# A change to a kernel

A Trainium2 kernel in Tile. Each change is traced through the code before it is run; then its result is given, and at the end why.

## The inputs

From the reference program:

~~~python
D_MODEL = 1024
BATCH = 1
SEQ = 512
DEPTH = 1
N_HEADS_A = 8
HEAD_DIM = 64
WIDTH_A = N_HEADS_A * HEAD_DIM
KV_RANK = 128
IDX_HEADS = 8
IDX_DIM = 64
TOPK_MAX = 256
N_HEADS_B = 8
WIDTH_B = N_HEADS_B * HEAD_DIM
BLOCK_Q = 128
N_BUCKETS = 32
MAX_EXACT = N_BUCKETS // 2
MAX_DISTANCE = 128
ATTN_SCALE = HEAD_DIM ** -0.5
IDX_SCALE = (IDX_HEADS ** -0.5) * (IDX_DIM ** -0.5)
N_GROUPS = 4
EXPERTS_PER_GROUP = 8
N_EXPERTS = N_GROUPS * EXPERTS_PER_GROUP
D_EXPERT = 256
TOP_K_INNER = 2
PLE_DIM = 256
EPS = 1e-6
_COLS = [
    ("q_a", WIDTH_A),
    ("c_kv", KV_RANK),
    ("q_idx", IDX_HEADS * IDX_DIM),
    ("k_idx", IDX_DIM),
    ("w_idx", IDX_HEADS),
    ("qkv_b", 3 * WIDTH_B),
    ("gate_a", D_MODEL),
    ("gate_b", D_MODEL),
]
IN_COLS = sum(c for _, c in _COLS)
kernel_name = "hybrid_dsa_stickbreak_hmoe_block"
_drawn_inputs = setup_inputs
def setup_inputs(seed: int = 0) -> dict:
    key = jax.random.key(seed)
    ks = jax.random.split(key, 24)
    f32 = jnp.float32
    def nrm(k, shape, fan_in):
        return jax.random.normal(k, shape, f32) * (fan_in ** -0.5)
    def gain(k, shape):
        return 1.0 + 0.05 * jax.random.normal(k, shape, f32)
    return {
        "x": jax.random.normal(ks[0], (BATCH, SEQ, D_MODEL), f32),
        "p": jax.random.normal(ks[1], (DEPTH, BATCH, SEQ, PLE_DIM), f32),
        "attn_norm": gain(ks[2], (DEPTH, D_MODEL)),
        "w_in": nrm(ks[3], (DEPTH, D_MODEL, IN_COLS), D_MODEL),
        "kv_norm": gain(ks[4], (DEPTH, KV_RANK)),
        "w_uk": nrm(ks[5], (DEPTH, N_HEADS_A, KV_RANK, HEAD_DIM), KV_RANK),
        "w_uv": nrm(ks[6], (DEPTH, N_HEADS_A, KV_RANK, HEAD_DIM), KV_RANK),
        "rel_bias": 0.5 * jax.random.normal(ks[7], (N_BUCKETS, N_HEADS_A), f32),
        "w_branch_a": nrm(ks[8], (DEPTH, WIDTH_A, D_MODEL), WIDTH_A),
        "w_branch_b": nrm(ks[9], (DEPTH, WIDTH_B, D_MODEL), WIDTH_B),
        "w_out": nrm(ks[10], (DEPTH, D_MODEL, D_MODEL), D_MODEL),
        "ffn_norm": gain(ks[11], (DEPTH, D_MODEL)),
        "w_r1": nrm(ks[12], (DEPTH, D_MODEL, N_GROUPS), D_MODEL),
        "b_r1": 0.01 * jax.random.normal(ks[13], (DEPTH, N_GROUPS), f32),
        "w_r2": nrm(ks[14], (DEPTH, N_GROUPS, D_MODEL, EXPERTS_PER_GROUP), D_MODEL),
        "b_r2": 0.01 * jax.random.normal(ks[15], (DEPTH, N_GROUPS, EXPERTS_PER_GROUP), f32),
        "w_gate": nrm(ks[16], (DEPTH, N_EXPERTS, D_MODEL, D_EXPERT), D_MODEL),
        "w_up": nrm(ks[17], (DEPTH, N_EXPERTS, D_MODEL, D_EXPERT), D_MODEL),
        "w_down": nrm(ks[18], (DEPTH, N_EXPERTS, D_EXPERT, D_MODEL), D_EXPERT),
        "ple_norm": gain(ks[19], (DEPTH, D_MODEL)),
        "w_ple_gate": nrm(ks[20], (DEPTH, D_MODEL, D_MODEL), D_MODEL),
        "w_ple": nrm(ks[21], (DEPTH, PLE_DIM, D_MODEL), PLE_DIM),
        "final_norm": gain(ks[22], (D_MODEL,)),
    }
def setup_inputs(seed=0):
    import zlib
    import numpy as np
    out = dict(_drawn_inputs(seed))
    spreads = {}
    factors = {'kv_norm': 3.131, 'b_r1': 8.0, 'b_r2': 6.96, 'ple_norm': 18.36}
    for name, (base, spread) in spreads.items():
        noise = np.random.default_rng([zlib.crc32(name.encode()), seed]).standard_normal(out[name].shape)
        drawn = base * np.exp(spread * noise) if base else spread * noise
        out[name] = jnp.asarray(drawn.astype(out[name].dtype))
    for name, factor in factors.items():
        out[name] = (out[name] * factor).astype(out[name].dtype)
    return out
~~~

## The kernel

This version passes the check below. Parts that the changes do not touch are left out, as marked.

~~~python
import math
from contextlib import ExitStack
import numpy as np
import concourse.bass as bass
import concourse.tile as tile
from concourse import mybir
from concourse._compat import with_exitstack
F32 = mybir.dt.float32
F32R = mybir.dt.float32r
I32 = mybir.dt.int32
AF = mybir.ActivationFunctionType
ALU = mybir.AluOpType
AX = mybir.AxisListType
PSUM = bass.MemoryType.PSUM
DRAM = bass.MemoryType.DRAM
PAR = dict(DEPTH=3, WPG=13, LP=8, PT=11, LA=1, T5S=0, T5L=2, ENG=('PE',), TMP=18, TMH=6, WRAW=3, RND=[3, 3, 3, 3, 4], TURN=2, ZF=[3, 6, 10, 14, 18, 22, 25, 29], SD=3, UA=17, NORM='dve', EV='mix', SL2='dve')
P = 128
S = 512
D = 1024
NT = S // P
KD = D // P
H = 8
# ... lines 23 to 28 stand in the diff
C_QA, C_CKV, C_QI, C_KI, C_WI = 0, 512, 640, 1152, 1216
C_QB, C_KB, C_VB, C_GA = 1224, 1736, 2248, 2760
def host_consts():
    c = np.zeros((P, 1280), np.float32)
    i = np.arange(P)
    c[:, 0:128] = np.eye(P)
    c[:, 128:256] = -(i[:, None] >= i[None, :]).astype(np.float32)
    c[:, 256:384] = (i[:, None] < i[None, :]).astype(np.float32)
    c[:, 384:896] = np.arange(512)[None, :]
    d = np.maximum(255 - np.arange(384), 0)
    big = 16 + np.floor(np.log(np.maximum(d, 1) / 16.0) / math.log(8.0) * 16 + 1e-9).astype(np.int64)
    bucket = np.where(d < 16, d, np.minimum(big, 31))
    c[:32, 896:1280] = (np.arange(32)[:, None] == bucket[None, :])
    return c
@with_exitstack
def hybrid_layer_kernel(ctx: ExitStack, tc: tile.TileContext, x, p, attn_norm, w_in, kv_norm, w_uk, w_uv,
                        rel_bias, w_branch_a, w_branch_b, w_out, ffn_norm, w_r1, b_r1, w_r2, b_r2,
                        w_gate, w_up, w_down, ple_norm, w_ple_gate, w_ple, final_norm, cst, out, dbg=None):
    nc = tc.nc
    dbg = dbg or {}
# ... lines 49 to 55 stand in the diff
        turn[key] += 1
        return bank(first + turn[key] % n, name)
    def pj(name):
        return rotate("pj", 0, 2, name)
    def at(name):
        return rotate("at", 2, 5, name)
    def aa(name):
        return rotate("aa", 5, 2, name)
    def ov(name):
        return bank(7, name)
    def mm3(o, lhs, rhs, first=True, last=True):
        nc.tensor.matmul(o, lhs[0], rhs[0], start=first, stop=False)
        nc.tensor.matmul(o, lhs[0], rhs[1], start=False, stop=False)
        nc.tensor.matmul(o, lhs[1], rhs[0], start=False, stop=last)
    V = nc.vector
    def pin(made):
        traced = list(nc.cur_bb.bb.instructions)
        at_ = next(i for i in reversed(range(len(traced))) if traced[i] is made.ins)
        prev = next((i for i in reversed(traced[:at_]) if i.engine == made.ins.engine
                     and not isinstance(i, mybir.InstRegisterMove)), None)
        if prev is not None:
            tc.add_manual_dep(made.ins, prev.name,
                              mybir.DependencyInfo(mybir.DependencyClass.NoSync, mybir.DependencyReason.DATA))
        return made
    nc.scalar.preload_act_table_set("natural_log_exp_and_others")
    xin = tc.alloc_tile_pool(name="xin", bufs=4, side="right")
    xs = []
    for t in range(NT):
        xt = xin.tile([P, D], F32, name="xt")
        nc.sync.dma_start(xt, x[0, t * P:(t + 1) * P, :])
        xs.append(xt)
    cst_sb = cp.tile([P, 640], F32, name="cst_sb")
    nc.scalar.dma_start(cst_sb[:, 0:128], cst[:, 0:128])
    norms = cp.tile([32, P], F32, name="norms")
# ... lines 90 to 96 left out
    iota_f = cst_sb[:, 128:256]
    relb = cp.tile([32, H], F32, name="relb")
    negones = cp.tile([P, P], F32R, name="negones")
    V.memset(negones.bitcast(F32), -1.0)
    mhalf = cp.tile([P, 1], F32, name="mhalf")
    V.memset(mhalf, -0.5)
    gains = cp.tile([P, 32], F32, name="gains")
    negtri, strict_r, ones_r = [cp.tile([P, P], F32R, name=n) for n in ("negtri", "strict_r", "ones_r")]
    V.memset(ones_r.bitcast(F32), 1.0)
    def rstd_of(ss, dst, n, hold=lambda made: made):
        hold(V.tensor_scalar(dst, ss, 1.0 / n, EPS, op0=ALU.mult, op1=ALU.add))
        hold(nc.gpsimd.tensor_tensor(dst, dst, mhalf.to_broadcast([P, dst.shape[1]]), op=ALU.pow))
    def split(hi, lo, raw, on="act", gain=None, hold=lambda made: made):
        if on == "pool":
            hold(nc.gpsimd.tensor_scalar(hi, raw, 1.0 if gain is None else gain, 1.0, op0=ALU.mult, op1=ALU.mult))
# ... lines 112 to 115 left out
        else:
            hold(V.scalar_tensor_tensor(lo, raw, gain, hi.bitcast(F32), op0=ALU.mult, op1=ALU.subtract))
    res = tc.alloc_tile_pool(name="res", bufs=1, reuse_waits="tile")
    prj = tc.alloc_tile_pool(name="prj", bufs=1, reuse_waits="tile")
    wpool = tc.alloc_tile_pool(name="wpool", bufs=1, reuse_waits="tile")
# ... lines 121 to 130 left out
    for f in FILLS:
# ... lines 132 to 134 left out
        elif kind == "uv":
            plan[f] = [(j * S, (j + 1) * S, dict(k=H), src[0].rearrange("h c d -> c h d"))
                       for j, src in enumerate((w_uk, w_uv))]
# ... lines 138 to 140 left out
    for c in range(4):
        for b, src in ((1, w_branch_b), (0, w_branch_a)):
            plan["br", b, c] = [(0, 1024, dict(k=4), src[0, :, c * 256:(c + 1) * 256].rearrange("(k p) c -> p k c", p=P))]
    for nh in range(2):
# ... lines 145 to 151 left out
    def w_load():
# ... lines 153 to 155 left out
        for lo_, hi_, kw, src in plan[key]:
            nc.sync.dma_start(raw[:, lo_:hi_].rearrange("p (k c) -> p k c", **kw), src)
        w_raw[key] = raw
    def w_split():
# ... lines 160 to 171 left out
        split(hi[:, :n], lo[:, :n], raw[:, :n], on="pool", **(dict(hold=pin) if w_pos[1] <= 2 else {}))
# ... lines 173 to 182 left out
    gp_ = bank(1, "gains_ps")
    nc.tensor.transpose(gp_[:, :32], norms, ident[:32, :32])
    ss = cp.tile([P, 4], F32, name="ss1")
    for t in range(NT):
        xt = xs[t]
        junk = xin.tile([P, D], F32, tag="junk", name="junk", bufs=1)
        nc.scalar.activation(junk, xt, AF.Square, accum_out=ss[:, t:t + 1])
        rstd_of(ss[:, t:t + 1], ss[:, t:t + 1], D, pin)
        pin(V.tensor_scalar(xt, xt, ss[:, t:t + 1], None, op0=ALU.mult))
    pin(V.tensor_copy(gains, gp_[:, :32]))
# ... lines 193 to 196 left out
    kp = pj("kidx_ps")
    tps = [bank(b, "xT_ps") for b in (2, 3, 4, 5, 6, 7, 0)]
# ... lines 199 to 204 left out
    def split_x(k):
        turn_x(NT - 1, k)
        split(hT[0][:, k, :], hT[1][:, k, :], tps[k], gain=gains[:, k:k + 1], hold=pin)
    def key_index(k):
        mm3(kp[:72], [w[:, k, :] for w in wki], [a[:, k, :] for a in hT], first=k == 0, last=k == KD - 1)
# ... lines 210 to 215 left out
    tps.append(bank(2, "xT_ps"))
# ... lines 217 to 221 left out
    xin.release()
    def proj_fm(key, dst, t0=0):
        w = take(key)
        for k in range(KD):
            mm3(dst[:, t0:], (w[0][:, k, :], w[1][:, k, :]), (hT[0][:, k, t0:], hT[1][:, k, t0:]),
                first=k == 0, last=k == KD - 1)
    att = tc.alloc_tile_pool(name="att", bufs=1)
# ... lines 229 to 235 left out
    def stack_q(src, r0, t0=0):
        q = att.tile([P, S], F32R, tag="qs", bufs=4, name="qs")
        o0 = 64 - r0
        nc.scalar.activation(q[r0:r0 + 64, t0:], src[r0:r0 + 64, t0:], AF.Copy)
        V.tensor_sub(q[o0:o0 + 64, t0:], src[r0:r0 + 64, t0:], q[r0:r0 + 64, t0:].bitcast(F32))
        return q
    def stack_k(src, r0):
        k = att.tile([P, 2, S], F32R, tag="ks", bufs=3, name="ks")
        o0 = 64 - r0
        nc.scalar.activation(k[r0:r0 + 64, 0], src[r0:r0 + 64], AF.Copy)
        nc.scalar.activation(k[o0:o0 + 64, 0], src[r0:r0 + 64], AF.Copy)
        V.tensor_sub(k[r0:r0 + 64, 1], src[r0:r0 + 64], k[r0:r0 + 64, 0].bitcast(F32))
        V.tensor_sub(k[o0:o0 + 64, 1], src[r0:r0 + 64], k[r0:r0 + 64, 0].bitcast(F32))
# ... lines 249 to 254 left out
    nc.scalar.activation(strict_r, tri[:, 128:256], AF.Copy)
# ... lines 256 to 260 left out
    def idx_proj(c):
        qp = pj("qidx_ps")
        proj_fm(("qi", c), qp, P)
        return [stack_q(qp, 64 * hh, P) for hh in range(2)]
    def idx_score(c, qs):
        for hh in range(2):
            h = 2 * c + hh
            for qb in range(1, 4):
                n = (qb + 1) * P
                sp = at("idx_ps")
# ... lines 271 to 274 left out
                if h == 0:
                    V.tensor_scalar(work[qb], r[:, :n], widx[:, qb, h:h + 1], None, op0=ALU.mult)
                else:
                    V.scalar_tensor_tensor(work[qb], r[:, :n], widx[:, qb, h:h + 1], work[qb],
                                           op0=ALU.mult, op1=ALU.add)
    late = {}
    def f_t5():
        rv = pj("rv_ps")
# ... lines 283 to 285 left out
        rv_d = late["rv_d"] = dr.tile([H, P * 384], F32, name="rv_d")
        nc.sync.dma_start(rv_d.rearrange("h (r m) -> h r m", m=384),
                          rvs[:H, None, :384].to_broadcast([H, P, 384]))
    def f_t5_load():
        rv_d = late["rv_d"]
        t5 = late["t5"] = att.tile([P, H, 256], F32, name="t5")
        nc.sync.dma_start(t5, bass.AP(tensor=rv_d.tensor, offset=rv_d.offset + 127,
                                      ap=[[383, P], [P * 384, H], [1, 256]]))
    def index_weights():
        wp = pj("widx_ps")
        for t in range(NT):
            nc.tensor.transpose(wp[:, t * H:(t + 1) * H], widxT[64:72, t * P:(t + 1) * P], ident[64:72, 64:72])
        V.tensor_scalar(widx.rearrange("p t h -> p (t h)"), wp[:, :NT * H], (H ** -0.5) * (HD ** -0.5), None, op0=ALU.mult)
# ... lines 299 to 306 left out
    nc.gpsimd.affine_select(work[0], work[0], pattern=[[-1, P]], compare_op=ALU.is_ge, fill=NEG, base=0,
                            channel_multiplier=1)
    def topk_rounds():
        for qb in range(1, 4):
            w = work[qb]
            d = w[:, qb * P:(qb + 1) * P]
            pin(nc.gpsimd.affine_select(
                d, d, pattern=[[-1, P]], compare_op=ALU.is_ge, fill=MASKED, base=0, channel_multiplier=1))
            for i in range(N_SEL // 8):
                top8 = att.tile([P, 8], F32, tag="top8", name="top8", bufs=2)
                pin(V.max(top8, w))
                V.match_replace(w, top8, w, TAKEN)
                if i == N_SEL // 8 - 1:
                    V.tensor_scalar(w, w, -3.3e38, NEG, op0=ALU.is_gt, op1=ALU.mult)
# ... lines 321 to 326 left out
    def fill(f):
        kind, i = f
        if kind in ("kb", "qb", "qa"):
            tag, sc = ("kpl", 1.0) if kind == "kb" else ("qpl", HD ** -0.5)
            pp = pj(kind + "_ps")
# ... lines 332 to 335 left out
        elif kind == "v":
            c, kh = i // 2, i % 2
            if i == 0:
                late["vb"] = att.tile([P, NT, S], F32, tag="v", bufs=2, name="vb")
            if kh == 0:
                late["vp"] = [pj("v_ps") for _ in range(2)]
            vp, vb = late["vp"], late["vb"]
            w = take(f, 4)
            for t in range(NT):
                o = vp[t // 2][:, (t % 2) * 256:(t % 2 + 1) * 256]
                for k in range(4):
                    hk = [a[:, 4 * kh + k, t * P:(t + 1) * P] for a in hT]
                    s_, l_ = kh == 0 and k == 0 and t % 2 == 0, kh == 1 and k == 3 and t % 2 == 1
                    nc.tensor.matmul(o, hk[0], w[0][:, k, :], start=s_, stop=False, skip_group_check=True)
                    nc.tensor.matmul(o, hk[0], w[1][:, k, :], start=False, stop=False, skip_group_check=True)
                    nc.tensor.matmul(o, hk[1], w[0][:, k, :], start=False, stop=l_, skip_group_check=True)
# ... lines 352 to 354 left out
        elif kind == "ckv":
            cps = pj("ckv_ps")
            proj_fm(f, cps)
            sq = late["sq"] = tmp("sq")
            nc.scalar.activation(sq, cps, AF.Square)
            cT = late["cT"] = tmp("cT")
            V.tensor_scalar(cT, cps, gains[:, 16:17], None, op0=ALU.mult)
        elif kind == "uv":
            uhi, ulo = take(f, 2)
            uk = late["uk"] = att.tile([P, 2, S], F32R, name="uk")
            V.tensor_copy(uk[:, 0], uhi[:, 0])
            V.tensor_copy(uk[:, 1], ulo[:, 0])
            va = late["va"] = att.tile([P, NT, S], F32, tag="v", bufs=2, name="va")
            for t in range(NT):
                vp = pj("va_ps")
                mm3(vp, [c[:, t * P:(t + 1) * P] for c in late["cs"]], (uhi[:, 1], ulo[:, 1]))
                nc.scalar.activation(va[:, t, :], vp, AF.Copy)
        else:
            gp = pj("gate_ps")
# ... lines 374 to 377 left out
    def ckv_norm():
        sps = pj("css_ps")
        for t in range(NT):
            nc.tensor.matmul(sps[:, t:t + 1], late["sq"][:, t * P:(t + 1) * P], ones_r.bitcast(F32)[:, 0:1], start=True, stop=True)
        rc = late["rc"] = att.tile([P, NT], F32, name="rc")
        rstd_of(sps[:, :NT], rc, P)
    def ckv_scale():
        rbp = pj("rb_ps")
        for t in range(NT):
            nc.tensor.transpose(rbp[:, t * P:(t + 1) * P], late["rc"][:, t:t + 1].to_broadcast([P, P]), ident)
        cT = late["cT"]
        V.tensor_mul(cT, cT, rbp)
        late["cs"] = [tmp("cs", F32R) for _ in range(2)]
        split(late["cs"][0], late["cs"][1], cT)
# ... lines 392 to 397 left out
    def strict_causal(t, b):
# ... lines 399 to 403 left out
        nc.gpsimd.affine_select(ap, ap, pattern=pat, compare_op=ALU.is_gt, fill=0.0, base=0, channel_multiplier=-1)
    def b_stack(h):
        hb[h] = {"qk": (stack_q(heads["qb", h // 2], 64 * (h % 2)), stack_k(heads["kb", h // 2], 64 * (h % 2)))}
    def b_z(h):
        q, k = hb[h]["qk"]
        zb, ts, sp = {}, {}, {}
        for b, js in ORDER:
            z = zb[b] = bank(2 + b, "z_ps")
            for j in js:
                n = (4 - j) * P
                o = z[:, BANK[j][1]:BANK[j][1] + n]
                nc.tensor.matmul(o, k[:, 0, j * P:(j + 1) * P], q[:, j * P:], start=j != 3, stop=False,
                                 skip_group_check=True)
                nc.tensor.matmul(o, k[:, 1, j * P:(j + 1) * P], q[:, j * P:], start=False, stop=True,
                                 skip_group_check=True)
# ... lines 419 to 421 left out
        for b, _ in ORDER:
            nc.scalar.activation(ts[b], ts[b], AF.Exp, scale=-1.0)
        for b, _ in ORDER:
            nc.scalar.activation(ts[b], ts[b], AF.Ln, bias=1.0)
            V.scalar_tensor_tensor(ts[b], zb[b][:, :WID[b]], 0.0, ts[b], op0=ALU.max, op1=ALU.add)
            strict_causal(ts[b], b)
        for b, _ in ORDER:
            m = WID[b]
            sp[b] = (tmpw(m, "sh", F32R), tmpw(m, "sl", F32R))
            if b == 2 and PAR['SL2'] == 'pool':
                nc.scalar.activation(sp[b][0], ts[b], AF.Copy)
                nc.gpsimd.tensor_tensor(sp[b][1], ts[b], sp[b][0].bitcast(F32), op=ALU.subtract)
# ... lines 434 to 436 left out
    def b_suffix(h):
        zb, sp = hb[h]["z"], hb[h]["sp"]
        av = hb[h]["av"] = {}
        for b, js in ((1, (3, 1)), (2, (2,)), (0, (0,))):
            z = zb[b]
            for j in js:
                c0, n = BANK[j][1], (4 - j) * P
                for i in range(j, 4):
                    si, ci = sp[BANK[i][0]], BANK[i][1]
                    m = (4 - i) * P
                    for part in range(2):
                        nc.tensor.matmul(z[:, c0 + (i - j) * P:c0 + n], negtri if i == j else negones,
                                         si[part][:, ci:ci + m], start=False, stop=(i == 3 and part == 1),
                                         skip_group_check=True)
            a = tmpw(WID[b], "ba")
            nc.scalar.activation(a, z[:, :WID[b]], AF.Exp)
            strict_causal(a, b)
            av[b] = a
    def b_out(pr):
        o_ps = pj("ob_ps")
        for j in range(4):
            b, c0 = BANK[j]
            for hh in range(2):
                h = 2 * pr + hh
                nc.tensor.matmul(o_ps[64 * hh:64 * hh + 64, j * P:], late["vb"][:, j, h * HD:(h + 1) * HD],
# ... lines 462 to 465 left out
    def a_stack(pr):
        ka = pj("ka_ps")
        uk = late["uk"]
        mm3(ka, [uk[:, i, pr * P:(pr + 1) * P] for i in range(2)], late["cs"])
        sa[pr] = ([stack_q(heads["qa", pr], 64 * hh) for hh in range(2)], [stack_k(ka, 64 * hh) for hh in range(2)])
    def a_bias(u):
# ... lines 472 to 474 left out
        t5 = late["t5"]
        ua[u] = []
        for h in (2 * pr, 2 * pr + 1):
            bm = tmp("bm")
            nc.gpsimd.tensor_tensor(bm[:, n - near:n], work[qb][:, n - near:n], t5[:, h, 256 - near:], op=ALU.add)
            if n > near:
                nc.gpsimd.tensor_scalar(bm[:, :n - near], work[qb][:, :n - near], t5[:, h, 0:1], 1.0,
                                        op0=ALU.add, op1=ALU.mult)
            ua[u].append(bm)
    def a_logits(u):
# ... lines 485 to 487 left out
        for hh in range(2):
            q, k = sa[pr][0][hh], sa[pr][1][hh]
            lg = aa("lg_ps")
            nc.tensor.matmul(lg[:, :n], q[:, qb * P:n], k[:, 0, :n], start=True, stop=False)
            nc.tensor.matmul(lg[:, :n], q[:, qb * P:n], k[:, 1, :n], start=False, stop=True)
# ... lines 493 to 495 left out
            V.tensor_tensor_reduce(out=pt[:, :n], in0=lg[:, :n], in1=bm[:, :n], scale=1.0, scalar=MASKED,
                                   op0=ALU.add, op1=ALU.max, accum_out=st[:, 0:1])
            V.tensor_scalar(st[:, 1:2], st[:, 0:1], -1.0, None, op0=ALU.mult)
            nc.scalar.activation(pt[:, :n], pt[:, :n], AF.Exp, bias=st[:, 1:2], accum_out=st[:, 2:3])
            V.reciprocal(st[:, 3:4], st[:, 2:3])
            if PAR['NORM'] == 'dve':
                V.tensor_scalar(pt[:, :n], pt[:, :n], st[:, 3:4], None, op0=ALU.mult)
            elif PAR['NORM'] == 'pool':
                nc.gpsimd.tensor_scalar(pt[:, :n], pt[:, :n], st[:, 3:4], 1.0, op0=ALU.mult, op1=ALU.mult)
            else:
                nc.scalar.activation(pt[:, :n], pt[:, :n], AF.Copy, scale=st[:, 3:4])
            pts.append(pt)
        ua[u] = pts
    def a_turn(u):
        n = (u % 4 + 1) * P
        out_ = []
        for hh in range(2):
            tp = aa("pT_ps")
            for c in range(n // P):
                nc.tensor.transpose(tp[:, c * P:(c + 1) * P], ua[u][hh][:, c * P:(c + 1) * P], ident)
            ptT = tmp("ptT")
            if hh and PAR['EV'] == 'mix':
                V.tensor_copy(ptT[:, :n], tp[:, :n])
            else:
                nc.scalar.activation(ptT[:, :n], tp[:, :n], AF.Copy)
            out_.append(ptT)
        ua[u] = out_
    def a_out(u):
        pr, qb = u // 4, u % 4
        n = (qb + 1) * P
        if qb == 0:
            sa[pr, "o"] = ov("oa_ps")
        o_ps = sa[pr, "o"]
        for kb in range(qb + 1):
            for hh in range(2):
                h = 2 * pr + hh
                nc.tensor.matmul(o_ps[64 * hh:64 * hh + 64, qb * P:n], late["va"][:, kb, h * HD:(h + 1) * HD],
# ... lines 533 to 538 left out
    def when(i, fn, *a):
        at_fill.setdefault(i, []).append((fn, a))
# ... lines 541 to 560 left out
    for i in range(max(at_fill) + 1):
# ... lines 562 to 569 left out
        if i == 0:
            idx_score(3, idx_last)
            if "score" in dbg:
                for qb in range(1, 4):
                    nc.sync.dma_start(dbg["score"][qb * P:(qb + 1) * P, :(qb + 1) * P], work[qb])
        run_rounds(48 if i + 2 >= UA[0] else PAR['RND'][i % len(PAR['RND'])])
    att.release()
    br = tc.alloc_tile_pool(name="br", bufs=1, reuse_waits="tile")
    xp = tc.alloc_tile_pool(name="xp", bufs=1, side="right", reuse_waits="tile")
    x2 = xp.tile([P, NT, D], F32, name="x2")
    mwa = tc.alloc_tile_pool(name="mwa", bufs=1, side="right", reuse_waits="tile")
    NA, NC, NB = 4, 2, 3
    G, E = 4, 8
    NE, NPR = G * E, G * E // 2
    slots = {"a": (mwa, NA)}
    wq = {}
    NU = 3 * NPR
# ... lines 587 to 590 left out
        return pool.tile([P, 2, 2048], dt, tag="mw", bufs=n, name=name)
# ... lines 592 to 597 left out
    def queue_load(dma):
# ... lines 599 to 601 left out
        queue.append(dma)
    def load_experts(upto, after=()):
        while loaded[0] < min(upto, NU):
# ... lines 605 to 607 left out
            for j in range(2):
                if u < 2:
                    src = (w_gate, w_up)[j][0, 2 * i:2 * i + 2].rearrange("e (p k) f -> p e (k f)", k=KD)
                    load = nc.sync.dma_start(w_[:, j, :].rearrange("p (e c) -> p e c", e=2), src[:, :, u * D:(u + 1) * D])
# ... lines 612 to 625 left out
    for c in range(4):
        prod = {}
        for b in (1, 0):
            ws = take(("br", b, c), 4)
            for g in range(2):
# ... lines 631 to 633 left out
                yp = pj("y_ps") if b == 0 else at("y_ps")
                for k in range(4):
                    mm3(yp, [w_[:, k, g * P:(g + 1) * P] for w_ in ws], [o[:, k, :] for o in os_[b]],
                        first=k == 0, last=k == 3)
# ... lines 638 to 646 left out
    gpm = cp.tile([P, KD], F32, name="gpm")
# ... lines 648 to 650 left out
    for g in range(G):
        nc.scalar.dma_start(wr[:, :, 4 + 8 * g:12 + 8 * g], w_r2[0, g].rearrange("(k p) e -> p k e", p=P))
    V.tensor_tensor(wr, wr, gains[:, 24:32, None].to_broadcast([P, KD, 36]), op=ALU.mult)
    rb = cp.tile([P, 36], F32, name="rb")
    nc.scalar.dma_start(rb[:, 0:4], b_r1.to_broadcast([P, 4]))
    nc.scalar.dma_start(rb[:, 4:36], b_r2[0].rearrange("g e -> (g e)")[None, :].to_broadcast([P, 32]))
    h2_d = dr.tile([S, D], F32, name="h2_d")
    ssh = cp.tile([P, 2, NT], F32, name="ssh")
    h2t = {}
    def add_x2(acc, t, nh):
        xd = x2[:, t, nh * S:(nh + 1) * S]
        V.tensor_add(xd, acc, xd)
        nc.scalar.activation(acc, xd, AF.Square, accum_out=ssh[:, nh, t:t + 1])
    def norm_h2(t):
        s2 = ssh[:, 1, t:t + 1]
        V.tensor_add(s2, ssh[:, 0, t:t + 1], s2)
        rstd_of(s2, s2, D)
        h2 = xp.tile([P, D], F32, tag="xg", bufs=2, name="h2")
        V.tensor_scalar(h2, x2[:, t, :], s2, None, op0=ALU.mult)
# ... lines 670 to 676 stand in the diff
        nc.scalar.activation(flat[:, :256], tp[:, :256], AF.Copy)
        V.tensor_copy(flat[:, 256:], tp[:, 256:])
        h2t[t, nh] = x2T
    def logits(t, nh):
        for k in range(4):
# ... lines 682 to 690 stand in the diff
        load_experts(kk + 1)
        for k2 in range(2):
            k = 2 * kk + k2
            for t in range(NT):
                mm3(accs[t], [m_[:, k, t * P:(t + 1) * P] for m_ in (mh, ml)], [w_[:, k2] for w_ in w],
                    first=k == 0, last=k == KD - 1)
    for t in range(NT):
        add_x2(accs[t], t, 0)
# ... lines 699 to 727 stand in the diff
    mwb = tc.alloc_tile_pool(name="mwb", bufs=1, reuse_waits="tile")
    slots["b"] = (mwb, NB)
    load_experts(NA + NC + NB - 1)
    small = [0]
# ... lines 732 to 841 stand in the diff
        st_[i] = {}
        st_[i]["in"] = nc.gpsimd.indirect_dma_start(out=g_, out_offset=None, in_=h2_d,
                                     in_offset=bass.IndirectOffsetOnAxis(ap=trow[:, i:i + 1], axis=0),
                                     bounds_check=S - 1, oob_is_err=False)
        gk = g_.rearrange("s (p k) -> s k p", k=KD)
        xT = []
        for half in range(2):
            xT.append(xp.tile([P, 4, P], F32, tag="xT", bufs=4, name="xT"))
            tp = at("xg_ps")
            for k in range(4):
                nc.tensor.transpose(tp[:, k * P:(k + 1) * P], gk[:, 4 * half + k, :], ident)
            for k in range(4):
                kk = 4 * half + k
                nc.scalar.activation(xT[half][:, k, :], tp[:, k * P:(k + 1) * P], AF.Copy, scale=gpm[:, kk:kk + 1])
        hT_ = mo.tile([P, S], F32R, tag="hotT", bufs=2, name="hotT")
        V.tensor_scalar(hT_, iota_t, tokf[:, i:i + 1], None, op0=ALU.is_equal)
        st_[i].update(xT=xT, hot=hT_, y={})
    def pair_gu(i):
        xT = st_[i]["xT"]
        gu_ps = pj("gu_ps")
# ... lines 862 to 865 left out
        hid = mo.tile([P, 256], F32, tag="hid", bufs=2, name="hid")
# ... lines 867 to 869 left out
    def pair_hid(i):
        hk = st_[i]["hid"].rearrange("s (p k) -> s k p", k=2)
        tp = pj("hid_ps")
        for k in range(2):
            nc.tensor.transpose(tp[:, k * P:(k + 1) * P], hk[:, k, :], ident)
        hidT = mo.tile([P, 2, P], F32, tag="hidT", bufs=2, name="hidT")
        V.tensor_copy(hidT.rearrange("p k t -> p (k t)"), tp[:, :256])
        st_[i]["hidT"] = hidT
    def pair_down(i):
        hidT = st_[i]["hidT"]
        w = tab[:, 1, i:i + 1]
        for nh in range(2):
            yp = at("yp")
# ... lines 883 to 886 left out
            y = [mo.tile([P, S], F32R, tag="y", bufs=4, name="y" + c) for c in "hl"]
            split(y[0], y[1], yp, gain=w)
            st_[i]["y"][nh] = y
    def pair_out(i, nh, ts=range(NT)):
        yh, yl = st_[i]["y"][nh]
        hT_ = st_[i]["hot"]
        for t in ts:
            cp_ = at("cmb_ps")
            nc.tensor.matmul(cp_, hT_[:, t * P:(t + 1) * P], yh, start=True, stop=False)
            nc.tensor.matmul(cp_, hT_[:, t * P:(t + 1) * P], yl, start=False, stop=True)
            xd = x2[:, t, nh * S:(nh + 1) * S]
            V.tensor_add(xd, cp_, xd)
# ... lines 899 to 908 stand in the diff
            wd_ = hr[:, 0, :].rearrange("p (k d) -> p k d", k=2)
            fh = hr[:, 1, D:].rearrange("p (f s) -> p f s", f=2)
            for t in range(NT):
                hr_ = hr[:, 1, :D]
                nc.sync.dma_start(hr_, h2_d[t * P:(t + 1) * P, :])
                hrk = hr_.rearrange("s (p k) -> s k p", k=KD)
                for k in range(KD):
                    tp = at("of_ps")
                    nc.tensor.transpose(tp[:, :P], hrk[:, k, :], ident)
                    V.tensor_scalar(hT2[:, k, t * P:(t + 1) * P], tp[:, :P], gpm[:, k:k + 1], None,
                                    op0=ALU.mult)
            fw2 = slot("a", F32, "fw")
            fw = [fw2[:, b, :].rearrange("p (k f) -> p k f", k=KD) for b in range(2)]
            with tc.For_i(0, NE, 1) as ei:
                for w_, src in zip(fw, (w_gate, w_up)):
                    nc.sync.dma_start(w_, src[0, bass.ds(ei, 1)].rearrange("o (p k) f -> p (o k) f", k=KD))
                nc.sync.dma_start(wd_, w_down[0, bass.ds(ei, 1)].rearrange("o (k p) f -> p (o k) f", p=P))
                for f in range(2):
                    pp = [pj("ofg"), pj("ofu")]
# ... lines 928 to 933 left out
                for t in range(NT):
                    for nh in range(2):
                        yp = ov("ofy")
# ... lines 937 to 940 left out
                        V.scalar_tensor_tensor(xd, yp, comb[:, t, 0:1], xd, op0=ALU.mult, op1=ALU.add)
                V.tensor_copy(rest[:, :, :NE - 1], comb[:, :, 1:])
                V.tensor_copy(comb[:, :, :NE - 1], rest[:, :, :NE - 1])
# ... lines 944 to 951 left out
    def ple_turn():
        for k in range(2):
            tp = at("pT_ps2")
            for t in range(NT):
                nc.tensor.transpose(tp[:, t * P:(t + 1) * P], ple["p"][:, t, k * P:(k + 1) * P], ident)
            nc.scalar.activation(ple["pT"][:, k, :], tp, AF.Copy)
    def ple_part(t):
        if t == 0:
            ple["pe"] = slot("a", F32, "pe").rearrange("p a (b d) -> p (a b) d", b=2)
        for nh in range(2):
            pp = at("pe_ps")
# ... lines 963 to 974 left out
    def split_wpg(nh, j, where):
        unit = slot(where, F32R, "wpg")
        for k in range(4 * j, 4 * j + 4):
            hi, lo = [unit[:, i, (k % 4) * S:(k % 4 + 1) * S] for i in range(2)]
            raw, g = graw[nh][:, k, :], gains[:, 8 + k:9 + k]
            if nh == 0:
                nc.scalar.activation(hi, raw, AF.Copy, scale=g)
                pin(V.scalar_tensor_tensor(lo, raw, g, hi.bitcast(F32), op0=ALU.mult, op1=ALU.subtract))
            else:
                nc.gpsimd.tensor_scalar(raw, raw, g, 1.0, op0=ALU.mult, op1=ALU.mult)
                nc.scalar.activation(hi, raw, AF.Copy)
                nc.gpsimd.tensor_tensor(lo, raw, hi.bitcast(F32), op=ALU.subtract)
            wpg[k, nh] = (hi, lo)
    ss3 = sm(5, NT)
    h3t = {}
    def turn_h3(t):
        xt = x2[:, t, :]
        if "x3" in dbg:
            nc.sync.dma_start(dbg["x3"][t * P:(t + 1) * P], xt)
# ... lines 994 to 996 left out
        for half in range(2):
            tp = at("h3_ps")
            for k in range(4):
                kk = 4 * half + k
                nc.tensor.transpose(tp[:, k * P:(k + 1) * P], xt[:, kk * P:(kk + 1) * P], ident)
            hi, lo = [hs[:, i, 4 * half:4 * half + 4, :].rearrange("p k t -> p (k t)") for i in range(2)]
            nc.scalar.activation(hi, tp, AF.Copy)
            pin(V.tensor_sub(lo, tp, hi.bitcast(F32)))
        s3 = ss3[:, 0, t:t + 1]
        junk = xp.tile([P, D], F32, tag="xg", bufs=2, name="junk3")
        nc.scalar.activation(junk, xt, AF.Square, accum_out=s3)
        rstd_of(s3, s3, D)
    ready = []
    def finish():
# ... lines 1011 to 1013 left out
        for n, c in enumerate(cuts):
            if n == 2:
                pin(V.scalar_tensor_tensor(xt[:, c], xt[:, c], s3, fin[:, c], op0=ALU.mult, op1=ALU.mult))
            elif n:
                pin(V.tensor_scalar(xt[:, c], xt[:, c], s3, None, op0=ALU.mult))
# ... lines 1019 to 1021 left out
    def gate_x3(t, nh):
# ... lines 1023 to 1025 left out
        for n, w in ((0, 256), (256, 256)) if last_ else ((0, S),):
            c = slice(nh * S + n, nh * S + n + w)
            gp = pj("pg_ps")[:, :w]
            for k in range(KD):
                mm3(gp, [h3t[t][:, i, k, :] for i in range(2)], [a[:, n:n + w] for a in wpg[k, nh]], first=k == 0,
# ... lines 1031 to 1033 left out
            pin(V.tensor_mul(y, y, ple["pe"][:, t, c]))
            pin(V.tensor_add(xt[:, c], xt[:, c], y))
            part = ss3[:, 2, t:t + 1] if nh or n else s3
            if n:
                pin(V.tensor_tensor_reduce(out=y, in0=xt[:, c], in1=xt[:, c], scale=1.0, scalar=0.0, op0=ALU.mult,
                                           op1=ALU.add, accum_out=part))
            else:
                nc.scalar.activation(y, xt[:, c], AF.Square, accum_out=part)
                nc.gpsimd.tensor_tensor(xt[:, c], xt[:, c], fin[:, c], op=ALU.mult)
            if ready:
                finish()
            if nh == 0 or last_ and n == 0:
                V.tensor_scalar(s3, s3 if nh == 0 else part, 1.0 / D, EPS if nh == 0 else s3, op0=ALU.mult, op1=ALU.add)
        if nh:
            pin(V.tensor_scalar(s3, part, 1.0 / D, s3, op0=ALU.mult, op1=ALU.add))
            nc.gpsimd.tensor_tensor(s3, s3, mhalf, op=ALU.pow)
            ready.append(t)
    LATE = NPR - 8
    pair_in(0)
    load_experts(NA + NC + NB, [st_[0]["in"]])
    for i in range(NPR):
        if i == LATE:
            only_b.append(1)
# ... lines 1057 to 1063 left out
        if i == NPR - 1:
# ... lines 1065 to 1067 left out
        if i + 1 < NPR:
# ... lines 1069 to 1072 left out
        if i == NPR - 1:
# ... lines 1074 to 1083 left out
    queue_load(nc.sync.dma_start(fin, final_norm[None, :].to_broadcast([P, D])))
    last = NPR - 1
# ... lines 1086 to 1090 left out
    pair_out(last, 1, (2,))
    turn_h3(1)
    pair_out(last, 0, (3,))
    pair_out(last, 1, (3,))
    ple_part(3)
    split_wpg(1, 0, "b")
    split_wpg(1, 1, "a")
    for nh in range(2):
        for t in range(NT):
            gate_x3(t, nh)
            if nh == 0 and t + 2 < NT:
                turn_h3(t + 2)
    finish()
# ... lines 1104 to 1109 stand in the diff
        "ffn_norm", "w_r1", "b_r1", "w_r2", "b_r2", "w_gate", "w_up", "w_down", "ple_norm", "w_ple_gate", "w_ple",
        "final_norm"]
_OUTS = [((1, 512, 1024), "float32")]
def kernel(**inputs):
    import numpy as _np
    import concourse.bacc as _bacc
    import concourse.tile as _tile
    from concourse import mybir as _mybir
    from concourse.bass_utils import run_bass_kernel_spmd as _run
    nc = _bacc.Bacc("TRN2", target_bir_lowering=False, num_devices=1)
    arrays, args = {}, []
    for name in _INS + ["consts"]:
        a = host_consts() if name == "consts" else _np.ascontiguousarray(inputs[name])
        arrays[f"in_{name}_dram"] = a
        args.append(nc.dram_tensor(f"in_{name}_dram", a.shape, _mybir.dt.from_np(a.dtype), kind="ExternalInput").ap())
    for i, (shape, dtype) in enumerate(_OUTS):
        dt = _mybir.dt.from_np(_np.dtype(dtype))
        args.append(nc.dram_tensor(f"out_{i}_dram", shape, dt, kind="ExternalOutput").ap())
# ... lines 1128 to 1132 left out
~~~

## The check

Each version is built for the chip and then run in the instruction-level simulator with its race detector on. The run must end, and the outputs must be finite and agree with the reference within bounds. A version can fail by a data race, a semaphore race, a deadlock, NaN or inf, wrong values, a read of memory that it has not written, or a refusal by the build. The simulator fills memory that was never written with NaN and refuses most reads of bytes that still belong to an earlier tile. Tile gives a tile its slot at its first write; tiles of one tag take their slots in the order in which the code first writes them, while other ready work may be reordered; a deadlock over slots is found when the kernel is built.

## Change 1, to the kernel above

~~~diff
--- before.py
+++ after.py
@@ -23,6 +23,7 @@
 HD = 64
 EPS = 1e-6
 NEG = -1.0e30
+GONE = 1024
 MASKED = -3.0e38
 TAKEN = -3.4e38
 N_SEL = 128
@@ -49,7 +50,7 @@
     cp = ctx.enter_context(tc.tile_pool(name="const", bufs=1))
     ps = ctx.enter_context(tc.tile_pool(name="ps", bufs=1, space=PSUM))
     dr = ctx.enter_context(tc.tile_pool(name="dr", bufs=1, space=DRAM))
-    turn = {"pj": 0, "at": 0, "aa": 0}
+    turn = {"pj": 0, "at": 0, "aa": 0, "x2T": 0}
     def bank(i, name):
         return ps.tile([P, S], F32, tag=f"bank{i}", bufs=1, name=name)
     def rotate(key, first, n, name):
@@ -670,7 +671,7 @@
         nc.sync.dma_start(h2_d[t * P:(t + 1) * P, :], h2)
     def turn_x2(t, nh):
         x2T = xp.tile([P, 4, P], F32, tag="xT", bufs=4, name="x2T")
-        tp = at("x2T_ps")
+        tp = rotate("x2T", 2, 2, "x2T_ps")
         for k in range(4):
             nc.tensor.transpose(tp[:, k * P:(k + 1) * P], x2[:, t, (4 * nh + k) * P:(4 * nh + k + 1) * P], ident)
         flat = x2T.rearrange("p k t -> p (k t)")
@@ -682,9 +683,88 @@
             nc.tensor.matmul(lgp[:, t * 36:(t + 1) * 36], h2t[t, nh][:, k, :], wr[:, 4 * nh + k, :],
                              start=t == 0 and nh == 0 and k == 0, stop=t == NT - 1 and nh == 1 and k == 3,
                              skip_group_check=True)
-        if nh:
-            V.scalar_tensor_tensor(lg[:, t, :], lgp[:, t * 36:(t + 1) * 36], ssh[:, 1, t:t + 1], rb, op0=ALU.mult,
-                                   op1=ALU.add)
+    CAP = 64
+    def route_setup():
+        rt = late["rt"] = tc.alloc_tile_pool(name="rt", bufs=1, side="right")
+        T = {}
+        for n, shape, dt in (("Es", (2, NT, NE), F32), ("hits", (NT, NE), F32R), ("goh", (NT, G), F32),
+                             ("oh12", (NT, 2, E), F32), ("m8", (NT, 8), F32), ("ix", (NT, 4), F32), ("r", (2, NT), F32),
+                             ("pos", (2, NT), F32), ("ov", (2, NT), F32), ("par", (2, NT), F32),
+                             ("iog", (G,), F32), ("ioe", (E,), F32), ("tok", (NT,), F32), ("lg", (NT, 36), F32)):
+            T[n] = rt.tile([P, *shape], dt, name="rt_" + n)
+        for n, w in (("iog", G), ("ioe", E)):
+            V.tensor_scalar(T[n], iota_f[:, :w], float(-w), None, op0=ALU.add)
+        nc.gpsimd.iota(T["tok"], pattern=[[P, NT]], base=-GONE, channel_multiplier=1, allow_small_or_imprecise_dtypes=True)
+        return T
+    def rtmp(n, shape, dt=F32, bufs=2):
+        return late["rt"].tile([P, *shape], dt, tag="rt_" + n, bufs=bufs, name="rt_" + n)
+    def route_pick(t):
+        lg, ix, m8 = T["lg"][:, t, :], T["ix"][:, t, :], T["m8"][:, t, :]
+        V.scalar_tensor_tensor(lg, lgp[:, t * 36:(t + 1) * 36], ssh[:, 1, t:t + 1], rb, op0=ALU.mult, op1=ALU.add)
+        gl, el = lg[:, 0:G], lg[:, G:].rearrange("p (g e) -> p g e", g=G)
+        goh, oh12, Es = T["goh"][:, t, :], T["oh12"][:, t], T["Es"][:, :, t, :]
+        def first(src, best, io, at_, dst):
+            oh = rtmp("oh", (E,))[:, :io.shape[1]]
+            V.scalar_tensor_tensor(oh, src, best, io, op0=ALU.is_equal, op1=ALU.mult)
+            V.tensor_reduce(at_, oh, axis=AX.X, op=ALU.min)
+            V.tensor_scalar(dst, io, at_, None, op0=ALU.is_equal)
+        V.tensor_reduce(ix[:, 0:1], gl, axis=AX.X, op=ALU.max)
+        first(gl, ix[:, 0:1], T["iog"], ix[:, 1:2], goh)
+        es4, es, es2 = rtmp("es4", (G, E)), rtmp("es", (E,)), rtmp("es2", (E,))
+        V.tensor_tensor(es4, el, goh[:, :, None].to_broadcast([P, G, E]), op=ALU.mult)
+        V.tensor_reduce(es, es4.rearrange("p g e -> p e g"), axis=AX.X, op=ALU.add)
+        V.max(m8, es)
+        first(es, m8[:, 0:1], T["ioe"], ix[:, 2:3], oh12[:, 0])
+        V.scalar_tensor_tensor(es2, oh12[:, 0], MASKED, es, op0=ALU.mult, op1=ALU.add)
+        first(es2, m8[:, 1:2], T["ioe"], ix[:, 3:4], oh12[:, 1])
+        V.tensor_tensor(Es.rearrange("p c (g e) -> p c g e", g=G), goh[:, None, :, None].to_broadcast([P, 2, G, E]),
+                        oh12[:, :, None, :].to_broadcast([P, 2, G, E]), op=ALU.mult)
+        V.tensor_add(T["hits"][:, t, :], Es[:, 0], Es[:, 1])
+    def route_rank(t):
+        n = NT - t
+        nc.tensor.matmul(rkp[:, t * NE:(t + 1) * NE], strict_r, T["hits"][:, t, :], start=t == 0, stop=False,
+                         skip_group_check=True)
+        nc.tensor.matmul(rkp[:, (t + 1) * NE:(NT + 1) * NE], ones_r, T["hits"][:, t:t + 1, :].to_broadcast([P, n, NE]),
+                         start=False, stop=t == NT - 1, skip_group_check=True)
+    def route_rows(t):
+        Es, r, pos, ov_, par = T["Es"][:, :, t, :], *[T[n][:, :, t] for n in ("r", "pos", "ov", "par")]
+        pairs = Es.rearrange("p c (a b) -> p c a b", b=2)
+        oh16, vtok = rtmp("oh16", (2, NPR)), rtmp("vtok", (2, NPR), F32R)
+        V.tensor_reduce(oh16, pairs, axis=AX.X, op=ALU.add)
+        V.tensor_reduce(par, pairs[:, :, :, 1], axis=AX.X, op=ALU.add)
+        V.tensor_scalar(vtok, oh16, T["tok"][:, t:t + 1], None, op0=ALU.mult)
+        junk = rtmp("junk", (2, NE))
+        V.tensor_tensor(junk, Es, rkp[:, None, t * NE:(t + 1) * NE].to_broadcast([P, 2, NE]), op=ALU.mult)
+        V.tensor_reduce(r, junk, axis=AX.X, op=ALU.add)
+        V.tensor_scalar(ov_, r, float(CAP), None, op0=ALU.is_ge)
+        V.scalar_tensor_tensor(pos, par, float(CAP), r, op0=ALU.mult, op1=ALU.add)
+        V.scalar_tensor_tensor(pos, ov_, 1000.0, pos, op0=ALU.mult, op1=ALU.add)
+        hot = rtmp("hot", (2, P), F32R)
+        for c in range(2):
+            V.tensor_scalar(hot[:, c, :], iota_f, T["pos"][:, c, t:t + 1], None, op0=ALU.is_equal)
+        return hot, vtok, oh16
+    def route_table(t, made):
+        hot, vtok, oh16 = made
+        for c in range(2):
+            nc.tensor.matmul(tabp[:, :NPR], hot[:, c, :], vtok[:, c, :], start=t == 0 and c == 0,
+                             stop=t == NT - 1 and c == 1)
+        return made
+    def route_weights(t, made):
+        hot, vtok, oh16 = made
+        lg, ix, m8 = T["lg"][:, t, :], T["ix"][:, t, :], T["m8"][:, t, :]
+        ge, cw, vcw = rtmp("ge", (8,)), rtmp("cw", (2,)), rtmp("vcw", (2, NPR))
+        V.tensor_scalar(ge[:, 0:4], lg[:, 0:G], ix[:, 0:1], None, op0=ALU.subtract)
+        V.tensor_sub(ge[:, 4:5], m8[:, 1:2], m8[:, 0:1])
+        nc.scalar.activation(ge[:, 0:5], ge[:, 0:5], AF.Exp)
+        V.tensor_reduce(ge[:, 5:6], ge[:, 0:4], axis=AX.X, op=ALU.add)
+        V.tensor_scalar(ge[:, 6:7], ge[:, 4:5], 1.0, ge[:, 5:6], op0=ALU.add, op1=ALU.mult)
+        V.reciprocal(cw[:, 0:1], ge[:, 6:7])
+        V.tensor_mul(cw[:, 1:2], cw[:, 0:1], ge[:, 4:5])
+        V.tensor_tensor(vcw, oh16, cw[:, :, None].to_broadcast([P, 2, NPR]), op=ALU.mult)
+        V.tensor_tensor(T["ov"][:, :, t], T["ov"][:, :, t], cw, op=ALU.mult)
+        for c in range(2):
+            nc.tensor.matmul(tabw[:, :NPR], hot[:, c, :].bitcast(F32), vcw[:, c, :], start=t == 0 and c == 0,
+                             stop=t == NT - 1 and c == 1)
     accs = [at("x2_ps") for _ in range(NT)]
     for kk in range(4):
         w = take(("wo", 0, kk), 2, 2)
@@ -699,29 +779,48 @@
     w1 = [take(("wo", 1, kk), 2, 3 - kk) for kk in range(4)]
     br.release()
     wpool.release()
+    T = route_setup()
     mwc = tc.alloc_tile_pool(name="mwc", bufs=1, side="right", reuse_waits="tile")
     slots["c"] = (mwc, NC)
     load_experts(NA + NC)
-    lgp = ov("lgp")
-    lg = cp.tile([P, NT, 36], F32, name="lg")
+    lgp, rkp, tabp, tabw = ov("lgp"), bank(5, "rkp"), bank(6, "tabp"), bank(4, "tabw")
+    rows = {}
     for t in range(NT):
         acc = pj("x2_ps")
         for k in range(KD):
             mm3(acc, [m_[:, k, t * P:(t + 1) * P] for m_ in (mh, ml)], [w_[:, k % 2] for w_ in w1[k // 2]],
                 first=k == 0, last=k == KD - 1)
-            if k == 3:
+            if k == 2:
                 turn_x2(t, 0)
                 if t:
                     turn_x2(t - 1, 1)
+            if k == 2 and t > 1:
+                route_rank(t - 2)
+                rows[t - 2] = route_rows(t - 2)
+            if k == 5:
+                logits(t, 0)
+                if t:
+                    logits(t - 1, 1)
+                    route_pick(t - 1)
+            if k == 6 and t > 1:
+                route_table(t - 2, rows[t - 2])
+                route_weights(t - 2, rows[t - 2])
         add_x2(acc, t, 1)
         norm_h2(t)
-        logits(t, 0)
-        if t:
-            logits(t - 1, 1)
-    turn_x2(NT - 1, 1)
-    logits(NT - 1, 1)
+    t = NT - 1
+    turn_x2(t, 1)
+    route_rank(t - 1)
+    rows[t - 1] = route_rows(t - 1)
+    logits(t, 1)
+    route_pick(t)
+    route_table(t - 1, rows[t - 1])
+    route_rank(t)
+    rows[t] = route_rows(t)
+    route_table(t, rows[t])
     if "x2" in dbg:
         nc.sync.dma_start(dbg["x2"].rearrange("(t p) d -> p t d", p=P), x2)
+    if "lg" in dbg:
+        nc.sync.dma_start(dbg["lg"].rearrange("(t p) c -> p t c", p=P), T["lg"])
     prj.release()
     res.release()
     mo = tc.alloc_tile_pool(name="mo", bufs=1, reuse_waits="tile")
@@ -732,110 +831,22 @@
     def sm(*shape):
         small[0] += 1
         return mo.tile([P, *shape], F32, name=f"sm{small[0]}")
-    if "lg" in dbg:
-        nc.sync.dma_start(dbg["lg"].rearrange("(t p) c -> p t c", p=P), lg)
-    gl = lg[:, :, 0:G]
-    el = lg[:, :, G:].rearrange("p t (g e) -> p t g e", g=G)
-    iom = {n: cp.tile([P, n], F32, name=f"iom{n}") for n in (G, E)}
-    for n in (G, E):
-        pin(V.tensor_scalar(iom[n], iota_f[:, :n], float(-n), None, op0=ALU.add))
-    tok = cp.tile([P, 2, NT], F32, name="tok")
-    nc.gpsimd.iota(tok, pattern=[[0, 2], [P, NT]], base=1, channel_multiplier=1, allow_small_or_imprecise_dtypes=True)
-    def bc(a, n):
-        return a[:, :, None].to_broadcast([P, a.shape[1], n])
-    def first_max(src, n, oh):
-        mx, ix = sm(NT), sm(NT)
-        V.tensor_reduce(mx, src, axis=AX.X, op=ALU.max)
-        V.tensor_tensor(oh, src, bc(mx, n), op=ALU.is_equal)
-        io = iom[n][:, None, :].to_broadcast([P, NT, n])
-        V.tensor_tensor(oh, oh, io, op=ALU.mult)
-        V.tensor_reduce(ix, oh, axis=AX.X, op=ALU.min)
-        V.tensor_tensor(oh, io, bc(ix, n), op=ALU.is_equal)
-        return mx
-    goh, oh12 = sm(NT, G), sm(2, NT, E)
-    gmx = first_max(gl, G, goh)
-    gohb = goh[:, :, :, None].to_broadcast([P, NT, G, E])
-    es4, es = sm(NT, G, E), sm(NT, E)
-    V.tensor_tensor(es4, el, gohb, op=ALU.mult)
-    V.tensor_reduce(es, es4.rearrange("p t g e -> p t e g"), axis=AX.X, op=ALU.add)
-    m1 = first_max(es, E, oh12[:, 0])
-    es2 = sm(NT, E)
-    V.scalar_tensor_tensor(es2, oh12[:, 0], MASKED, es, op0=ALU.mult, op1=ALU.add)
-    m2 = first_max(es2, E, oh12[:, 1])
-    CAP = 64
-    Es = sm(2, NT, NE)
-    for c in range(2):
-        V.tensor_tensor(Es[:, c].rearrange("p t (g e) -> p t g e", g=G), gohb,
-                        oh12[:, c, :, None, :].to_broadcast([P, NT, G, E]), op=ALU.mult)
-    hits = mo.tile([P, NT, NE], F32R, name="hits")
-    V.tensor_add(hits, Es[:, 0], Es[:, 1])
-    rkp = ov("rkp")
-    nc.tensor.matmul(rkp[:, :NT * NE], strict_r, hits.rearrange("p t e -> p (t e)"), start=True, stop=False,
-                     skip_group_check=True)
-    for u in range(NT):
-        n = NT - u
-        nc.tensor.matmul(rkp[:, (u + 1) * NE:(NT + 1) * NE], ones_r, hits[:, u:u + 1, :].to_broadcast([P, n, NE]),
-                         start=False, stop=u == NT - 1, skip_group_check=True)
-    ev = Es.rearrange("p c t (a b) -> p (c t) a b", b=2)
-    oh16, par = sm(2 * NT, NPR), sm(2 * NT)
-    V.tensor_reduce(oh16, ev, axis=AX.X, op=ALU.add)
-    V.tensor_reduce(par, ev[:, :, :, 1], axis=AX.X, op=ALU.add)
-    t1, r, ov_, pos = sm(2, NT * NE), sm(2 * NT), sm(2 * NT), sm(2 * NT)
-    V.tensor_tensor(t1, Es.rearrange("p c t e -> p c (t e)"), rkp[:, None, :NT * NE].to_broadcast([P, 2, NT * NE]),
-                    op=ALU.mult)
-    V.tensor_reduce(r, t1.rearrange("p c (t e) -> p (c t) e", e=NE), axis=AX.X, op=ALU.add)
-    V.scalar_tensor_tensor(pos, par, float(CAP), r, op0=ALU.mult, op1=ALU.add)
-    V.tensor_scalar(ov_, r, float(CAP), None, op0=ALU.is_ge)
-    V.scalar_tensor_tensor(pos, ov_, 1000.0, pos, op0=ALU.mult, op1=ALU.add)
-    ge, gs_, pg = sm(NT, G), sm(NT), sm(NT)
-    V.tensor_tensor(ge, gl, bc(gmx, G), op=ALU.subtract)
-    nc.scalar.activation(ge, ge, AF.Exp)
-    V.tensor_reduce(gs_, ge, axis=AX.X, op=ALU.add)
-    V.reciprocal(pg, gs_)
-    ex, cw = sm(NT), sm(2, NT)
-    V.tensor_sub(ex, m2, m1)
-    nc.scalar.activation(ex, ex, AF.Exp)
-    V.tensor_scalar(cw[:, 0], ex, 1.0, None, op0=ALU.add)
-    V.reciprocal(cw[:, 0], cw[:, 0])
-    V.tensor_mul(cw[:, 1], ex, cw[:, 0])
-    for c in range(2):
-        V.tensor_mul(cw[:, c], cw[:, c], pg)
-    vtok = mo.tile([P, 2 * NT, NPR], F32R, name="vtok")
-    V.tensor_tensor(vtok, oh16, bc(tok.rearrange("p c t -> p (c t)"), NPR), op=ALU.mult)
-    vcw = sm(2 * NT, NPR)
-    V.tensor_tensor(vcw, oh16, bc(cw.rearrange("p c t -> p (c t)"), NPR), op=ALU.mult)
-    tabp, tabw = ov("tabp"), pj("tabw")
-    hots = []
-    for j in range(2 * NT):
-        if j % 4 == 0:
-            hot4 = mo.tile([P, 4, P], F32R, tag="y", bufs=4, name="hot4")
-        hot = hot4[:, j % 4, :]
-        V.tensor_scalar(hot, iota_f, pos[:, j:j + 1], None, op0=ALU.is_equal)
-        nc.tensor.matmul(tabp[:, :NPR], hot, vtok[:, j, :], start=j == 0, stop=j == 2 * NT - 1)
-        hots.append(hot)
-    for j in range(2 * NT):
-        nc.tensor.matmul(tabw[:, :NPR], hots[j].bitcast(F32), vcw[:, j, :], start=j == 0, stop=j == 2 * NT - 1)
     trow = mo.tile([P, NPR], I32, name="trow")
-    empty = sm(NPR)
-    V.tensor_scalar(empty, tabp[:, :NPR], 0.0, 4096.0, op0=ALU.is_equal, op1=ALU.mult)
-    V.scalar_tensor_tensor(trow, tabp[:, :NPR], -1.0, empty, op0=ALU.add, op1=ALU.add)
+    V.tensor_scalar(trow, tabp[:, :NPR], float(GONE), None, op0=ALU.add)
+    for i in (t - 1, t):
+        route_weights(i, rows[i])
     xg = []
     for i in range(2):
         g_ = xp.tile([P, D], F32, tag="xg", bufs=2, name=f"xg{i}")
         nc.gpsimd.memset(g_, 0.0)
         xg.append(g_)
     tokf, tab = sm(NPR), sm(2, NPR)
-    V.tensor_scalar(tokf, tabp[:, :NPR], -1.0, None, op0=ALU.add)
+    V.tensor_scalar(tokf, tabp[:, :NPR], float(GONE), None, op0=ALU.add)
     V.tensor_copy(tab[:, 1, :], tabw[:, :NPR])
-    if "tab" in dbg:
-        V.tensor_copy(tab[:, 0, :], tabp[:, :NPR])
-        nc.sync.dma_start(dbg["tab"], tab.rearrange("p a b -> p (a b)"))
     cntf = sm(1)
     V.tensor_reduce(cntf, rkp[:, 128:128 + NE], axis=AX.X, op=ALU.max)
     cnti = mo.tile([P, 1], I32, name="cnti")
     V.tensor_copy(cnti, cntf)
-    over = sm(2, NT)
-    V.tensor_mul(over.rearrange("p c t -> p (c t)"), ov_, cw.rearrange("p c t -> p (c t)"))
     st_ = {}
     def pair_in(i):
         g_ = xg[i % 2]
@@ -899,10 +910,9 @@
     def overflow():
         most = nc.values_load(cnti[0:1, 0:1], min_val=0, max_val=2 * S)
         with tc.If(most > CAP):
-            comb = sm(NT, NE)
-            V.tensor_tensor(comb, Es[:, 0], bc(over[:, 0], NE), op=ALU.mult)
-            rest = t1[:, 0].rearrange("p (t e) -> p t e", e=NE)
-            V.tensor_tensor(rest, Es[:, 1], bc(over[:, 1], NE), op=ALU.mult)
+            comb, rest = sm(NT, NE), sm(NT, NE)
+            for c, to in enumerate((comb, rest)):
+                V.tensor_tensor(to, T["Es"][:, c], T["ov"][:, c, :, None].to_broadcast([P, NT, NE]), op=ALU.mult)
             V.tensor_add(comb, comb, rest)
             hT2 = slot("a", F32, "hT2").rearrange("p a (k t) -> p (a k) t", t=S)
             hr = slot("a", F32, "hr")
@@ -1104,6 +1114,7 @@
     mwb.release()
     mo.release()
     mwc.release()
+    late["rt"].release()
     mwa.release()
     xp.release()
 _INS = ["x", "p", "attn_norm", "w_in", "kv_norm", "w_uk", "w_uv", "rel_bias", "w_branch_a", "w_branch_b", "w_out",
~~~

### Trace

1. Hunks in order.
 - `GONE = 1024` is new, and `turn` gains the key `"x2T"`.
 - `turn_x2` takes PSUM banks 2 and 3 through `rotate("x2T", 2, 2, ...)` instead of `at`.
 - `logits` loses its `lg` write. `CAP` moves up, and eight routing helpers appear with a new right-side pool `rt`.
 - The nh=1 loop interleaves routing per token tile. `lgp, rkp, tabp, tabw` sit in banks 7, 5, 6 and 4.
 - The batched routing is removed. `trow` and `tokf` become `tabp + 1024`.
 - `overflow` reads `T["Es"]` and `T["ov"]`, and `rest` gets its own tile. `late["rt"].release()` is added at the end.

2. Banks. Can x2T, the tables and the `accs` tiles block each other? `at` rotates over banks 2 to 6, so `accs` holds four of them. Each is released by its `add_x2(accs[t], t, 0)`, which is written before the nh=1 loop. In the loop `acc` uses banks 0/1, x2T 3,2,3,2..., and the tables 4, 5, 6, 7. The next `at` tile is `xg_ps` in `pair_in(0)`, written after the last reads of `rkp` (`cntf`), `tabp` (`tokf`) and `tabw` (the `tab` copy). First-write order per tag agrees with release order.

3. Loop trips.
 - t=0: at k=2 `turn_x2(0,0)`; at k=5 `logits(0,0)`.
 - t=1: at k=2 `turn_x2(1,0)` and `turn_x2(0,1)`; at k=5 `logits(1,0)`, `logits(0,1)`, `route_pick(0)`.
 - t=2: at k=2 the turns, `route_rank(0)`, rows 0; at k=5 pick 1; at k=6 table 0 and weights 0.
 - t=3: rank 1, rows 1, pick 2, table 1, weights 1.
 - Tail: turn(3,1), rank 2, rows 2, logits(3,1), pick 3, table 2, rank 3, rows 3, table 3; later weights 2 and 3.

 `logits(t,0)` needs `x2[:, t, :512]`, finished by the nh=0 adds; `logits(t-1,1)` needs `add_x2(acc, t-1, 1)` from the previous trip. `route_pick(t-1)` reads `ssh[:, 1, t-1]` after `norm_h2(t-1)`. Every producer precedes its consumer, so in-order PE does not wait on later work for its data.

4. PSUM bits of `lgp`. The start is still only on (0,0,k=0), first in that bank. (1,0) writes columns 36:72 under clear bits, and (0,1) adds to 0:36. The columns are disjoint, as the Trainium skill's PSUM page requires when one starting matmul serves several groups.

5. `rkp`. Rank 0: `strict_r` writes 0:32 with start, then `ones_r` writes 32:160 (n=4), overwriting where bits are clear. Rank 1 adds 32:64 and 64:160 (n=3). Rank 3 adds 96:128 and 128:160 (n=1, stop). When `route_rows(t)` reads `t*32:(t+1)*32`, that block holds the ones of tiles 0..t-1 and its own strict count, so it is final. These are reads between matmuls in one bank; Tile's same-bank tracking orders the two engines, and that page allows a synchronised read of a partial sum. Columns 128:160 end as totals, which `cntf` reads after rank 3.

6. `tabp` and `tabw`. Each starts at `t == 0 and c == 0` and stops at t=3, c=1, with no other group in its bank. Is `t` still 3 at `for i in (t - 1, t)`? `t = NT - 1` sets it, and no printed line between reassigns it in this scope. Both weights calls precede the `tab` copy.

7. Scratch rings, `bufs=2`. `hot`, `vtok` and `oh16` of rows 0 and 1 fill both slots. Rows 2 needs slot 0, last read by weights 0 at t=2, k=6. Rows 3 needs slot 1, last read by weights 1 at t=3, k=6. Both readers are written earlier. Weights 2 and 3 then read rows 2 and 3 before anything replaces them. No slot cycle.

 The `xT` ring of 4: first writes (0,0),(1,0),(0,1),(2,0),(1,1). The fifth waits on `logits(0,0)`, written in trip 0. Closed.

8. Selection. `first` forms `(src == best) * io`, with `io` running from -n to -1; the minimum names the first match. `V.max(m8, es)` takes 8 values, sorted, so `m8[:, 1:2]` is the second. After `es2` masks the first winner, the largest remaining value equals `m8[:, 1:2]`, also on ties, because 0·MASKED leaves the other entries as they were. Values are copied, so equality is exact.

9. Shapes. The `Es` product is [P,2,4,8]: `goh` has steps 0,1,0 and `oh12` 8,0,1, three free dimensions. The removed product needed three as well (`oh12[:, c, :, None, :]`, steps 8,0,1). `junk` reads one PSUM operand (`rkp`) and one SBUF operand. GpSimd only gets `iota` into SBUF.

10. Table values. `tok` is 128t + p - 1024, from -1024 to -513. A filled slot gives `trow` = token; an empty slot sums to 0 and gives 1024 > 511, which `bounds_check=S - 1, oob_is_err=False` drops, leaving the memset rows. `tokf` = 1024 for an empty slot: does it match `iota_t`? Its defining line is left out, but `hT_` is 512 wide and the constant columns run 0..511, so no match. Does float32r hold `vtok` exactly? Integers of magnitude up to 1023 need 10 bits where the old ones up to 511 needed 9; the Trainium skill does not state that format's width. The hi/lo scheme implies a usable mantissa but does not prove the tenth bit.

11. Weights. `ge[:, 0:5]` is wholly written before `Exp`. cw0 = 1/((1+e)·sum) and cw1 = cw0·e, equal algebraically to the old product with `pg`. `T["ov"]` is multiplied by `cw` only after `pos` used it, so `overflow` sees the same product as the old `over`. `comb` and `rest` keep [P,NT,NE].

12. Names and lifetime. Every persistent `rt` tile has its own name; `cp` already keeps list-built tiles apart by `name=n`. `rt_Es` and `rt_es` differ in case. All slices of `Es`, `hits`, `pos` and `ov` are written for t=0..3 before whole-tile reads. Right-side order is xp, mwa, rt, mwc; release is mwc, rt, mwa, xp, properly nested. The removed `lg`, `iom`, `tok`, `hits`, `over` have no printed later reader.

13. Space. Persistent `rt` tiles, with small ones padded to 32 bytes, take 2848 bytes per partition; the rings take 3904, of which `hot` is 2048: 6752 in all. `mo` loses 5792 and gains 512 for `rest`; `cp` loses about 672. Late growth is about 0.8 KB. While `res` and `prj` are still live it is about 6 KB, and their sizes are in left-out lines, so that total cannot be formed.

14. Weighing. No fault follows from the printed lines. The riskiest new access is DVE reading `rkp` between the matmuls of a group still open; the starting matmul happening only at t=0 and block t being complete after `route_rank(t)` settle the values it reads. What remains is the unseen space total before `prj.release()` and the float32r width. The forecast is a pass.

Verdict before the run: it passes the check (chance of passing: 82 in 100).

### Result

The version passed the check.

## Why change 1 passed

A near version deadlocked:

~~~text
DeadlockException: Deadlock detected!
Tile x2T_ps_4298 (needed by I-4299, InstMatmult from kernel.py::676) is waiting for a slot of tag 'bank4' of pool 'ps' (bufs=1); all of that tag's slots are held by tabw_3947.
Tile ew_4453 (needed by I-4454, InstDMACopy from kernel.py::612) is waiting for a slot of tag 'mw' of pool 'mwa' (bufs=4); all of that tag's slots are held by ew_3773, ew_3806, ew_3838, ew_3870.
If the tiles on a line above must be live at the same time, raise bufs= for their tag or give some of them another tag.
  line 1139, in kernel: with _tile.TileContext(nc) as tc:
~~~

From that version to this one:

~~~diff
--- before.py
+++ after.py
@@ -672,5 +672,5 @@
     def turn_x2(t, nh):
         x2T = xp.tile([P, 4, P], F32, tag="xT", bufs=4, name="x2T")
-        tp = rotate("x2T", 2, 3, "x2T_ps")
+        tp = rotate("x2T", 2, 2, "x2T_ps")
         for k in range(4):
             nc.tensor.transpose(tp[:, k * P:(k + 1) * P], x2[:, t, (4 * nh + k) * P:(4 * nh + k + 1) * P], ident)
~~~

The easiest place to break is the bank that the last transposes take while the tables sit open. `tabw` holds `bank(4, "tabw")` from its first write, `route_weights(0, ...)` in trip t=2 at k=6, until the `tab` copy, which follows weights 2 and 3.

With `rotate("x2T", 2, 2, ...)` the eight calls take banks 3, 2, 3, 2, 3, 2, 3, 2, so none touches bank 4.

With a count of 3 they take 3, 4, 2, 3, 4, 2, 3, 4. The second and fifth calls use bank 4 before `tabw` is first written. The eighth, `turn_x2(3, 1)`, comes after it. That transpose feeds `logits(3, 1)`, then `route_pick(3)`, `route_rank(3)`, `route_rows(3)` and `route_weights(3)`, which must run before the `tab` copy frees bank 4: a cycle.

The message names this pair: `x2T_ps_4298` waits for 'bank4', held by `tabw_3947`. That a tile takes its slot at its first write is the check's rule; the cycle is in the code. The second line, `ew_4453` waiting in pool `mwa`, is likely a consequence, since expert slots are freed by pair work behind the routing.

On a chip. No chip run of this version is shown, and a pass in the simulator leaves that open.

The trace in hindsight. The forecast was right. Step 2 decided it: x2T on banks 3 and 2, the tables on 4 to 7. It did not walk the eighth call, though its alternation is correct.

Step 10 has two false counts. "Integers of magnitude up to 1023" should be 1024, since `tok` starts at -1024. "the old ones up to 511" should be 512, since the old `iota` had `base=1`. The same step says that a dropped index leaves the memset rows. That holds only for the first two pairs: the two `xg` tiles are cleared once and reused through `xg[i % 2]`, so from the third pair on such a row can hold what an earlier pair gathered.

Step 14 named the `rkp` reads as the riskiest access; the near version shows the x2T banks were the tight place.

Steps 10 and 13 rested partly on left-out lines (`iota_t`, the space total). The pass settles that the pools fit and, for the simulator only, that the table values come out close enough. The other sums recount.

To carry over. When a PSUM accumulator is held open across a loop that also rotates banks, list the bank of every rotation call, including those after the loop, and check that none takes the accumulator's bank while the accumulator still depends on that call.
